# A change to a kernel

A Trainium2 kernel in Tile. Each change is traced through the code before it is run; then its result is given, and at the end why.

## The inputs

From the reference program:

~~~python
D_MODEL = 2048
BATCH = 1
SEQ = 256
DEPTH = 1
N_HEADS = 16
HEAD_DIM = 128
D_LIN = N_HEADS * HEAD_DIM
CONV_QKV = 4
CHUNK = 64
POOL_WINDOWS = (2, 4, 8, 16)
N_POOL_GROUPS = len(POOL_WINDOWS)
D_POOL = D_MODEL
POOL_GROUP_DIM = D_POOL // N_POOL_GROUPS
D_FF = 5632
CONV_FFN = 3
EPS = 1e-6
D_IN_PROJ = 4 * D_LIN + 2 * N_HEADS + D_POOL + 2 * D_MODEL
kernel_name = "hybrid_gdn_pool_convglu_trunk"
_drawn_inputs = setup_inputs
def setup_inputs(seed: int = 0) -> dict:
    key = jax.random.key(seed)
    ks = jax.random.split(key, 20)
    f32 = jnp.float32
    def nrm(k, shape, scale):
        return jax.random.normal(k, shape, f32) * scale
    def gain(k, shape):
        return 1.0 + 0.02 * jax.random.normal(k, shape, f32)
    x = jax.random.normal(ks[0], (BATCH, SEQ, D_MODEL), f32)
    a_init = jax.random.uniform(ks[4], (DEPTH, N_HEADS), f32, 1.0, 16.0)
    dt = jnp.exp(jax.random.uniform(ks[5], (DEPTH, N_HEADS), f32, np.log(1e-3), np.log(1e-1)))
    dt_bias = dt + jnp.log(-jnp.expm1(-dt))
    return {
        "x": x,
        "norm_mix_w": gain(ks[1], (DEPTH, D_MODEL)),
        "w_in": nrm(ks[2], (DEPTH, D_MODEL, D_IN_PROJ), D_MODEL ** -0.5),
        "conv_qkv_w": nrm(ks[3], (DEPTH, CONV_QKV, 3 * D_LIN), CONV_QKV ** -0.5),
        "a_log": jnp.log(a_init),
        "dt_bias": dt_bias,
        "gdn_norm_w": gain(ks[6], (DEPTH, HEAD_DIM)),
        "pool_w": nrm(ks[7], (DEPTH, N_POOL_GROUPS, POOL_GROUP_DIM, POOL_GROUP_DIM), POOL_GROUP_DIM ** -0.5),
        "pool_scale": gain(ks[8], (DEPTH, D_POOL)),
        "w_out": nrm(ks[9], (DEPTH, D_MODEL, D_MODEL), D_MODEL ** -0.5),
        "norm_ffn_w": gain(ks[10], (DEPTH, D_MODEL)),
        "w_up": nrm(ks[11], (DEPTH, D_MODEL, 2 * D_FF), D_MODEL ** -0.5),
        "conv_ffn_w": nrm(ks[12], (DEPTH, CONV_FFN, D_FF), CONV_FFN ** -0.5),
        "conv_ffn_b": nrm(ks[13], (DEPTH, D_FF), 0.02),
        "w_down": nrm(ks[14], (DEPTH, D_FF, D_MODEL), D_FF ** -0.5),
        "norm_final_w": gain(ks[15], (D_MODEL,)),
    }
def setup_inputs(seed=0):
    import zlib
    import numpy as np
    out = dict(_drawn_inputs(seed))
    spreads = {}
    factors = {'norm_mix_w': 3.73,
     'gdn_norm_w': 26.761,
     'pool_scale': 22.147,
     'norm_ffn_w': 15.191,
     'conv_ffn_b': 21.378,
     'norm_final_w': 7.545}
    for name, (base, spread) in spreads.items():
        noise = np.random.default_rng([zlib.crc32(name.encode()), seed]).standard_normal(out[name].shape)
        drawn = base * np.exp(spread * noise) if base else spread * noise
        out[name] = __import__('jax').numpy.asarray(drawn.astype(out[name].dtype))
    for name, factor in factors.items():
        out[name] = (out[name] * factor).astype(out[name].dtype)
    return out
~~~

## The kernel

This version passes the check below. Parts that the changes do not touch are left out, as marked.

~~~python
from contextlib import ExitStack
from itertools import chain
import concourse.bass as bass
import concourse.tile as tile
from concourse import bass_utils, mybir
from concourse._compat import with_exitstack
F32 = mybir.dt.float32
F32R = mybir.dt.float32r
I32 = mybir.dt.int32
AF = mybir.ActivationFunctionType
ALU = mybir.AluOpType
P = 128
S = 256
D = 2048
NH = 16
KD = D // P
DFF = 5632
KF = DFF // P
EPS = 1e-6
WINDOWS = (2, 4, 8, 16)
PAD = 16
NB = 128 + PAD + 128
C_Q, C_K, C_V, C_Z = 0, 2048, 4096, 6144
C_B, C_P, C_GA, C_GB = 8192, 8224, 10272, 12320
B0 = 32
NR = P // B0
AHEAD = 2
WAIT = 5
LATE = (26, 24, 22, 18)
# ... lines 30 to 50 left out
):
    nc = tc.nc
    mm = nc.tensor.matmul
    cpool = ctx.enter_context(tc.tile_pool(name="cpool", bufs=1))
    big = ctx.enter_context(tc.tile_pool(name="big", bufs=1))
    wpool = ctx.enter_context(tc.tile_pool(name="wpool", bufs=3))
    dpool = ctx.enter_context(tc.tile_pool(name="dram", bufs=2, space=bass.MemoryType.DRAM))
    psm = ctx.enter_context(tc.tile_pool(name="psm", bufs=2, space=bass.MemoryType.PSUM))
    psg = ctx.enter_context(tc.tile_pool(name="psg", bufs=4, space=bass.MemoryType.PSUM))
    cnt = [0]
    def nm(s):
        cnt[0] += 1
        return f"{s}_{cnt[0]}"
    def pg(shape=(P, 512)):
        return psg.tile(list(shape), F32, tag="g", name=nm("psg"))
    def cols(w, base, nk):
        return [w[c * 256 : (c + 1) * 256, base : base + 512].rearrange("(k p) f -> p k f", p=P)
                for c in range(nk // 2)]
# ... lines 69 to 81 left out
    NUP = DFF // 512
    TWO = (1, 2, 3, 4, 5, 6, 7, 9)
    chunks_of = [()] + [(1, 0) if c in TWO else (0,) for c in range(1, NUP)]
    UP_PARTS = ("T1", "11", "T2", "21", "T3", "22", "T4")
    up_w = [(cols(w_up[0], 512 * c, KD), cols(w_up[0], DFF + 512 * c, KD)) for c in range(NUP)]
    up_steps = []
    TAIL = 3
    for c in range(NUP):
        kps = [kp for kp in range(KD // 2) if kp // 2 not in chunks_of[c]]
        gate_steps, up_only = ([("plain", c, col, kp) for kp in kps] for col in range(2))
        tail = min(6, len(kps)) if c + 1 in TWO else TAIL
        up_steps += gate_steps[:tail]
        for a, b in zip(gate_steps[tail:], up_only):
# ... lines 95 to 99 left out
        parts = [[("part", c + 1, what, ch) for what in UP_PARTS] for ch in chunks_of[c + 1]]
        if len(rest) == 4:
            up_steps += [rest.pop(0)]
        up_steps += [("loads", c + 1)]
        if c + 1 in TWO:
            first_four = [parts[ch][n] for ch in range(2) for n in (0, 1)] + [parts[ch][2] for ch in range(2)]
            if len(rest) == 3:
                rest = rest[:2] + [None] + rest[2:] + [None, None]
            for a, b in zip(first_four, rest):
# ... lines 109 to 120 left out
    for n, src in enumerate(srcs):
        if isinstance(src, tuple):
            what, ch = src[2:]
            if src[1] not in TWO:
                behind = {"T1": [(n, "T2", 0)], "T2": [(n, "T3", 0), (n, "T4", 0)]}.get(what, [])
            elif src[1] - 1 in TWO:
                behind = {("11", 1): [(n, "T1", 0), (n + 1, "T2", 1)], ("T1", 0): [(n + 1, "T2", 0)],
                          ("T2", 0): [(n, "T3", 1)], ("21", 0): [(n, "T3", 0)],
                          ("T3", 0): [(n, "T4", 1)], ("22", 1): [(n, "T4", 0)]}.get((what, ch), [])
            else:
                behind = {("11", 1): [(n, "T1", 0), (n + 1, "T2", 1)], ("T1", 0): [(n + 1, "T2", 0)],
                          ("T2", 1): [(n, "T3", 1), (n + 1, "T4", 1)],
                          ("T2", 0): [(n, "T3", 0), (n + 1, "T4", 0)]}.get((what, ch), [])
            for at_, sum_, of in behind:
                sums_behind.setdefault(at_, []).append((src[1], sum_, of))
    down = [cols(w_down[0], 512 * c, KF) for c in range(4)]
    SEVEN = ((8, 9, 10, 7), (7, 8, 9, 10))
    PRODUCTS = ("11", "T1", "22", "T3", "T2", "21", "T4")
    DIRECT = [c for c in range(KF // 4) if c not in SEVEN[0]]
    LAST = DIRECT[-2:]
    steps = [[], []]
    kept = {}
    def stream(half, direct, gaps, keeps=()):
        todo = [(kp, c) for d in direct for kp in (2 * d, 2 * d + 1) for c in (2 * half, 2 * half + 1)]
        used = [0]
        def plain(n):
            for _ in range(n):
                kp, c = todo.pop(0)
                steps[half].append(("plain", kp, c))
                srcs.append(down[c][kp])
                used[0] += 1
                if used[0] in keeps:
                    i = keeps.index(used[0])
                    kp, c = ends[4 + i]
                    kept[len(srcs)] = i
                    steps[half].append(("keep",))
                    srcs.append(down[c][kp])
        for (n, behind), chunk in zip(gaps, SEVEN[half]):
            plain(n)
            for i, what in enumerate(PRODUCTS):
                steps[half].append(("part", chunk, what))
                srcs.append((half, chunk, what))
                if i in behind:
                    plain(1)
        plain(len(todo))
    ends = [(2 * d + j, c) for d in LAST for c in (2, 3) for j in range(2)]
    FIVE, FOUR = (1, 2, 3, 4, 5), (1, 3, 4, 6)
    stream(0, DIRECT, ((6, FIVE), (1, FIVE), (1, FOUR), (1, (1, 3, 4))))
    stream(1, DIRECT[:-2], ((3, FIVE), (0, FOUR), (0, FOUR), (0, FOUR)), (8, 12, 16, 20))
    srcs += [down[c][kp] for kp, c in ends[:4]]
    made = []
    taken = [0]
    loads = []
    last_load = [None]
    last_split = [None]
    splits = []
    HALVES = 2
    def weights(ahead=AHEAD):
        begin(taken[0] + ahead + 1)
        taken[0] += 1
        return made[taken[0] - 1]
    def load_part(n, k):
        if n == len(loads):
            if isinstance(srcs[n], tuple):
                loads.append(quarter(*srcs[n]))
                return
            loads.append(wpool.tile(list(srcs[n].shape), F32, tag="raw", name=nm("raw"), bufs=4))
        last_load[0] = nc.sync.dma_start(loads[n][:, k], srcs[n][:, k]).ins
    quarters = {}
    up_quarters = {}
    UP_BUFFER = {"11": 0, "T1": 1, "T2": 1, "T3": 0, "21": 2, "22": 3, "T4": 1}
    UP_HOMES = ((("xt0", "xt1", "xt2", "xt3"), ("hhi8", "hlo8", "hhi9", "hlo9")),
                (("xt0", "xt2", "xt1", "xt3"), ("hhi6", "hlo6", "hhi7", "hlo7")))
    def quad_load(c, n):
        ch, i = n // 4, (1, 0, 3, 2)[n % 4]
        up_quarters[c, ch, i] = fp.tile([P, 2, 512], F32, tag=UP_HOMES[1 - c % 2][ch][i], name=nm("quad"))
        with tc.issue_after(last_load[0]):
            last_load[0] = nc.sync.dma_start(up_quarters[c, ch, i], up_w[c][i % 2][2 * ch + i // 2]).ins
    def up_sum(c, what, ch):
        b11, b12, b21, b22 = (up_quarters.get((c, ch, i)) for i in range(4))
        for out_, plus_, minus_ in {"T1": [(b12, b12, b11)], "T2": [(b12, b22, b12)],
                                    "T3": [(b11, b12, b11)], "T4": [(b12, b21, b12)]}[what]:
            with tc.issue_after(last_split[0]):
                nc.vector.tensor_tensor(out_, plus_, minus_, op=ALU.subtract)
    ORDER = ("11", "12", "22", "21")
    homes = [("xt0", "xt1", "xt2", "xt3"), ("x1a", "x1b", "x2a", "x2b")]
    while len(homes) < 8:
        homes.append((homes[-2][2], homes[-2][3], homes[-1][1], homes[-1][0]))
    asked = [(g, i) for g in range(8) for i in range(4)]
    def next_quarter():
        if asked:
            g, i = asked.pop(0)
            half, chunk, what, home = g // 4, SEVEN[g // 4][g % 4], ORDER[i], homes[g][i]
            r = (fp if home[:2] == "xt" else big).tile([P, 2, 512], F32, tag=home, name=nm("quad"))
            nc.gpsimd.dma_start(r, down[2 * half + int(what[1]) - 1][2 * chunk + int(what[0]) - 1])
            quarters[half, chunk, what] = r
    def quarter(half, chunk, what, ch=0):
        if half == "up":
            return up_quarters[chunk, ch, UP_BUFFER[what]]
        b11, b12, b21, b22 = (quarters.get((half, chunk, w)) for w in ("11", "12", "21", "22"))
        sums = {"T1": (b11, b12, b11), "T3": (b12, b22, b12), "T2": (b22, b22, b11), "T4": (b21, b21, b22)}
        return sums[what] if what in sums else quarters[half, chunk, what]
    def load(n):
        while len(loads) < min(len(srcs), n):
            m = len(loads)
            for k in range(2) if m < HALVES else (slice(None),):
                load_part(m, k)
    def high_half(n, k):
        if k == 0:
            made.append(tuple(wpool.tile([P, 2, 512], F32R, tag=tag, name=nm(tag)) for tag in ("whi", "wlo")))
        if n or k:
            nc.scalar.copy(made[n][0][:, k], loads[n][:, k])
        else:
            nc.vector.tensor_copy(made[n][0][:, k], loads[n][:, k])
    def low_half(n, k):
        hi, lo = made[n]
        nc.vector.tensor_tensor(lo[:, k], loads[n][:, k], hi[:, k].bitcast(F32), op=ALU.subtract)
    def begin_half(n, k):
        high_half(n, k)
        low_half(n, k)
    def begin(n):
        while len(made) < min(len(srcs), n):
            load(len(made) + 1)
            raw = loads[len(made)]
            if isinstance(raw, tuple):
                raw, plus, minus = raw
                nc.vector.tensor_tensor(raw, plus, minus, op=ALU.subtract)
            src = srcs[len(made)]
            shape = list(raw.shape)
            keep = kept.get(len(made))
            hi = wpool.tile(shape, F32R, tag="whi", name=nm("whi")) if keep is None else \
                mtile(keep, shape, F32R, nm("khi"))
            nc.scalar.copy(hi, raw)
            if shape[1] == 8:
                lo = None
                nc.vector.tensor_tensor(hi[:, :, 32:64], raw[:, :, 0:32], hi[:, :, 0:32].bitcast(F32),
                                        op=ALU.subtract)
            else:
                lo = wpool.tile(shape, F32R, tag="wlo", name=nm("wlo")) if keep is None else \
                    mtile(4 + keep, shape, F32R, nm("klo"))
                last_split[0] = nc.vector.tensor_tensor(lo, raw, hi.bitcast(F32), op=ALU.subtract).ins
                splits.append(last_split[0])
            made.append((hi, lo))
            for more in sums_behind.get(len(made) - 1, ()):
                up_sum(*more)
            if isinstance(src, tuple) and src[0] != "up" and src[2] in ("T1", "T3", "T2", "T4"):
                next_quarter()
    side_work = [iter(())]
    def side():
        next(side_work[0], None)
    def drain():
        for _ in side_work[0]:
            pass
    def pm():
        return psm.tile([P, 2, 512], F32, tag="m", name=nm("psm"))
# ... lines 276 to 309 left out
    def merged(ps, dst):
        for f in range(4):
            low_half = fp.tile([P, S], F32, tag="lh", bufs=3, name=nm("lh"))
            nc.scalar.copy(low_half, ps[f][:, 1, :])
            nc.vector.tensor_tensor(dst[:, f, :], ps[f][:, 0, :], low_half, op=ALU.add)
        return dst
    def turned(src):
        out = []
        for f2 in range(2):
            pt = pg([P, 2, S])
            for ff in range(2):
                f = 2 * f2 + ff
                for t in range(2):
                    nc.tensor.transpose(pt[:, ff, t * P : (t + 1) * P], src[:, t, f * P : (f + 1) * P], ident)
            out.append(pt)
        return out
    ones = cpool.tile([P, P], F32, name="ones")
    nc.gpsimd.memset(ones, 1.0)
    ident = cpool.tile([P, P], F32, name="ident")
    nc.gpsimd.affine_select(ident, ones, pattern=[[-1, P]], compare_op=ALU.is_equal, fill=0.0, base=0,
                            channel_multiplier=1)
    epsx = cpool.tile([P, 2], F32, name="epsx")
    nc.gpsimd.memset(epsx, -0.5)
    pr0 = pm()
    def runup(n):
        for _ in range(n):
            mm(pr0[:, 0, :P], ones, ones, start=True, stop=True)
    runup(7)
    def mtile(i, shape, dt, name):
        return big.tile(shape, dt, tag=f"m{i}", name=name)
    mix = tc.tile_pool(name="mix", bufs=1)
    mp = mix.__enter__()
    nmrows = mp.tile([KD, P], F32, tag="w1", name="nmrows")
    rows = nc.scalar.dma_start(nmrows, norm_mix_w[0].rearrange("(r p) -> r p", p=P))
    first = cpool.tile([P, 1], F32, name="first")
    with tc.issue_after(rows.ins):
        nc.scalar.copy(first, ones[:, 0:1])
    x0 = [mtile(c, [P, 2, 512], F32, f"x0_{c}") for c in range(4)]
    def load_x(c, begin=0, end=512):
        nc.sync.dma_start(x0[c][:, :, begin:end],
                          x[0, :, c * 512 + begin : c * 512 + end].rearrange("(t p) d -> p t d", p=P))
# ... lines 351 to 358 left out
    nmw = cpool.tile([P, KD], F32, name="nmw")
    def features(name):
        whole_ = [big.tile([P, 4, 2, S], F32R, tag=f"x{i}", name=f"{name}{i}") for i in (0, 3)]
        first_, last_ = ([w[:, 2 * j : 2 * j + 2] for j in range(2)] for w in whole_)
        between = [big.tile([P, 2, 2, S], F32R, tag=f"x{i}", name=f"{name}{i}") for i in ("1a", "1b", "2a", "2b")]
        return first_ + between + last_
    def both(parts, k):
        return parts[k // 2][:, k % 2]
    xhl = features("xhl")
    def turn_x(c, ks=range(4)):
        pts = []
        for k in (4 * c + k for k in ks):
            pt = pg([P, S])
            for t in range(2):
                nc.tensor.transpose(pt[:, t * P : (t + 1) * P], x0[c][:, t, (k % 4) * P : (k % 4 + 1) * P], ident)
            pts.append((k, pt))
        return pts
    def parts_x(pts):
        for k, pt in pts:
            high, low = (both(xhl, k)[:, n, :] for n in range(2))
            hi = nc.scalar.activation(high, pt, AF.Copy, scale=nmw[:, k : k + 1])
            lo = nc.vector.scalar_tensor_tensor(low, pt, nmw[:, k : k + 1], high.bitcast(F32),
                                                op0=ALU.mult, op1=ALU.subtract)
        return hi.ins, lo.ins
    ssq4 = cpool.tile([P, 2, 4], F32, tag="ssq4", name="ssq4a")
    def square_x(c):
        for t in range(2):
            junk = cpool.tile([P, 512], F32, tag="sqj", name=nm("junk"))
            nc.scalar.activation(junk, x0[c][:, t, :], AF.Square, accum_out=ssq4[:, t, c : c + 1])
    def xh(k, t):
        return both(xhl, k)[:, 0, t * P : (t + 1) * P]
    def xl(k, t):
        return both(xhl, k)[:, 1, t * P : (t + 1) * P]
    ps_k0 = pm()
    def products_k0(c, kks, hi, lo, passes=(0, 1, 2)):
        for w, part in (((hi, xh), (hi, xl), (lo, xh))[n] for n in passes):
            for kk in kks:
                k = 2 * c + kk
                for t in range(2):
                    mm(ps_k0[:, t, :], part(k, t), w[:, kk, :], start=(k == 0 and w is hi and part is xh),
                       stop=(k == KD - 1 and w is lo))
    def tile_k0(c):
        products_k0(c, range(2), *weights(-1))
    with tc.manual_schedule(engines={mybir.EngineType.PE, mybir.EngineType.DVE, mybir.EngineType.Activation}):
        pt = pg()
        nc.tensor.transpose(pt[:, :KD], nmrows, ident[:KD, :KD])
# ... lines 405 to 408 left out
        runup(4)
        products_k0(0, (0,), *made[0], (0,))
        high_half(0, 1)
        parts_x(turn_x(0, (1,)))
        low_half(0, 1)
        products_k0(0, (0,), *made[0], (2, 1))
        pts = turn_x(0, (2, 3))
        parts_x(pts[:1])
        begin_half(1, 0)
        products_k0(0, (1,), *made[0])
        parts_x(pts[1:])
        begin_half(1, 1)
        products_k0(1, (0,), *made[1])
        taken[0] = HALVES
        for c in range(4):
            if c:
# ... lines 425 to 434 left out
            else:
                products_k0(1, (1,), *made[1])
        square_x(3)
    NV = 16 + KF
    V_FFN, V_CB = 0, 16
    vrows = mp.tile([NV, P], F32, tag="th", name="vrows")
    cqrows = mp.tile([96, 2, P], F32, tag="cy", bufs=2, name="cqrows")
    cfrows = mp.tile([66, 2, P], F32, tag="cy", bufs=2, name="cfrows")
    alb = cpool.tile([P, NH], F32, name="alb")
    dtb = cpool.tile([P, NH], F32, name="dtb")
    gwb = mp.tile([P, P], F32, name="gwb")
    with tc.issue_after(last_act):
        nc.scalar.dma_start(cqrows, conv_qkv_w.rearrange("o j (r p) -> (o j r) p", p=P)
                            .rearrange("(a q) p -> q a p", a=2))
# ... lines 449 to 455 left out
    vec = cpool.tile([P, NV], F32, name="vec")
# ... lines 457 to 459 left out
    cqw = cpool.tile([P, 192], F32, name="cqw")
# ... lines 461 to 464 left out
    cfw = cpool.tile([P, 132], F32, name="cfw")
# ... lines 466 to 469 left out
    def scales(g):
        psb = mp.tile([P, 512], F32, tag="psb", name=nm("psb"))
        with tc.issue_after(last_act):
            nc.scalar.dma_start(psb, pool_scale[0, 512 * g : 512 * g + 512].partition_broadcast(P))
        return psb
    last_pow = [None]
    def rstd_rows(ssq, dst):
        ms = cpool.tile([P, 2], F32, name=nm("ms"))
        nc.vector.tensor_scalar(ms, ssq, 1.0 / D, EPS, op0=ALU.mult, op1=ALU.add)
        rs = cpool.tile([P, 2], F32, name=nm("rs"))
# ... lines 480 to 483 left out
        for t in range(2):
            dg = cpool.tile([P, P], F32, tag="diag", bufs=2, name=nm("diag"))
# ... lines 486 to 489 left out
    ssq = cpool.tile([P, 2], F32, name="ssq")
    nc.vector.tensor_reduce(ssq, ssq4, axis=mybir.AxisListType.X, op=ALU.add)
    rs1 = rstd_rows(ssq, None)
    rsh = cpool.tile([P, 2], F32, name="rsh")
    nc.vector.tensor_scalar(rsh, rs1, 0.5, None, op0=ALU.mult)
    rsq = cpool.tile([P, 2], F32, name="rsq")
    nc.vector.tensor_scalar(rsq, rs1, 0.25, None, op0=ALU.mult)
    tri = mp.tile([P, P], F32, name="tri")
    nc.gpsimd.affine_select(tri, ones, pattern=[[1, P]], compare_op=ALU.is_ge, fill=0.0, base=0,
                            channel_multiplier=-1)
    low = mp.tile([P, P], F32, name="low")
    nc.gpsimd.affine_select(low, ones, pattern=[[-1, P]], compare_op=ALU.is_gt, fill=0.0, base=0,
                            channel_multiplier=1)
    idb = mp.tile([P, 8, B0], F32, name="idb")
# ... lines 504 to 508 left out
    tio = mp.tile([P, PAD], F32, name="tio")
    nc.gpsimd.iota(tio, pattern=[[1, PAD]], base=1, channel_multiplier=0, allow_small_or_imprecise_dtypes=True)
    icnt = mp.tile([P, 4, PAD], F32, name="icnt")
# ... lines 512 to 514 left out
    idh = mp.tile([P, P], F32, name="idh")
    nc.vector.tensor_scalar(idh, ident, 0.5, None, op0=ALU.mult)
    id2 = mp.tile([64, 32], F32, name="id2")
    nc.vector.tensor_tensor(id2, ident[:64, 0:32], ident[:64, 32:64], op=ALU.add)
    sel = mp.tile([P, 4, 32], F32, name="sel")
# ... lines 520 to 528 left out
    bat = mp.tile([64, 2, S], F32, tag="w2", name="bat")
# ... lines 530 to 534 left out
    bas = mp.tile([P, 2, 32], F32, name="bas")
    for t in range(2):
        nc.vector.tensor_scalar(bas[:, t, :], pbt[:, t, :], rs1[:, t : t + 1], None, op0=ALU.mult)
    beta = mp.tile([P, 2, NH], F32, name="beta")
    nc.scalar.activation(beta, bas[:, :, 0:NH], AF.Tanh, scale=0.5)
    nc.vector.tensor_scalar(beta, beta, 0.5, 0.5, op0=ALU.mult, op1=ALU.add)
    av = mp.tile([P, 2, NH], F32, name="av")
    nc.vector.tensor_tensor(av, bas[:, :, NH : 2 * NH], dtb.unsqueeze(1).to_broadcast([P, 2, NH]), op=ALU.add)
    na = mp.tile([P, 2, NH], F32, name="na")
    nc.vector.tensor_scalar(na, av, -1.0, None, op0=ALU.mult)
    nc.vector.tensor_tensor(na, na, av, op=ALU.min)
    uu = mp.tile([P, 2, NH], F32, name="uu")
    nc.scalar.activation(uu, na, AF.Exp)
    s1 = mp.tile([P, 2, NH], F32, name="s1")
# ... lines 549 to 551 left out
    s2 = mp.tile([P, 2, NH], F32, name="s2")
    nc.vector.tensor_tensor(s2, s1, s1, op=ALU.mult)
    lp = mp.tile([P, 2, NH], F32, name="lp")
# ... lines 555 to 561 left out
    ea = mp.tile([P, NH], F32, name="ea")
    nc.scalar.activation(ea, alb, AF.Exp)
    nc.vector.tensor_scalar(ea, ea, -1.0, None, op0=ALU.mult)
    glog = mp.tile([P, 2, NH], F32, name="glog")
    nc.vector.tensor_tensor(glog, lp, ea.unsqueeze(1).to_broadcast([P, 2, NH]), op=ALU.mult)
    mid = mp.tile([P, P], F32, tag="jk", name="mid")
    nc.vector.tensor_scalar(mid, tri, tri[:, 63:64], None, op0=ALU.subtract)
    crs = mp.tile([NH, 2, P], F32, name="crs")
    crd = dpool.tile([4, 4 * S], F32, tag="crd", bufs=1, name="crd")
    cumc = mp.tile([P, 2, NH], F32, name="cumc")
    tail = mp.tile([P, NH], F32, name="tail")
    head = mp.tile([P, NH], F32, name="head")
    nhead = mp.tile([P, NH], F32, name="nhead")
# ... lines 575 to 592 left out
    bands = mp.tile([P, NB], F32, name="bands")
    Ta = mp.tile([P, 8, P], F32, name="T")
    TTa = mp.tile([P, 8, P], F32, name="TT")
# ... lines 596 to 609 left out
    half = mp.tile([P, 2, 1], F32, name="half")
# ... lines 611 to 613 left out
    SH = 3
    vrow = dpool.tile([4, SH + S, 512], F32, tag="vrow", bufs=1, name="vrow")
    zr = mp.tile([P, 2, 512], F32, tag="mv", name="zr")
    nc.vector.memset(zr[:SH, 0, :], 0.0)
    for g in range(4):
        with tc.issue_after(last_act):
            nc.scalar.dma_start(vrow[g, 0:SH, :], zr[:SH, 0, :])
    def evict(ps, by=None):
        by = rs1 if by is None else by
        e = mp.tile([P, 2, 512], F32, tag="ev", bufs=1, name=nm("ev"))
        for t in range(2):
            nc.scalar.activation(e[:, t, :], ps[:, t, :], AF.Copy, scale=by[:, t : t + 1])
        return e
    def v_taps(g):
        taps = []
        for n, tag in enumerate(("sz", "yb")):
            tp = mp.tile([P, 2, 512], F32, tag=tag, name=nm("taps"))
            for i in range(2):
                with tc.issue_after(last_load[0]):
                    nc.sync.dma_start(tp[:, i, :], conv_qkv_w[0, 2 * n + i, C_V + 512 * g : C_V + 512 * g + 512]
                                      .partition_broadcast(P))
                taps.append(tp[:, i, :].unsqueeze(1).to_broadcast([P, 2, 512]))
        taps_of[g] = taps
# ... lines 637 to 639 left out
    def v_moved(e, g, vt):
        nc.vector.tensor_tensor(vt, e, taps_of[g][3], op=ALU.mult)
        moved_of[g] = []
        splits_of[g] = len(splits)
        for j in (1, 2, 3):
            m = mp.tile([P, 2, 512], F32, name=nm("mv"), **(dict(tag="cy", bufs=2) if j < 3 else dict(tag="mv")))
            nc.sync.dma_start(m, vrow[g, SH - j : SH - j + S, :].rearrange("(t p) d -> p t d", p=P))
            moved_of[g].append(m)
    def v_conv(g, vt):
        vt = vt.rearrange("p t h d -> p t (h d)")
        for n, (j, m) in enumerate(zip((2, 1, 0), moved_of[g])):
            with tc.issue_after(splits[splits_of[g] + n + (3 if g == 0 else 0)]):
                nc.vector.tensor_tensor(m, m, taps_of[g][j], op=ALU.mult)
            nc.vector.tensor_tensor(vt, vt, m, op=ALU.add)
            yield
        th = mp.tile([P, 2, 512], F32, tag="th", name=nm("th"))
        nc.scalar.activation(th, vt, AF.Tanh)
        yield
        nc.vector.scalar_tensor_tensor(vt, th, 1.0, vt, op0=ALU.add, op1=ALU.mult)
        yield
    def conv_silu(e, kind, g, dst):
        pts = turned(e)
        y = mp.tile([P, 4, S], F32, tag="cy", bufs=2, name=nm("cy"))
# ... lines 663 to 665 left out
            def w(j):
                return cqw[:, j * 48 + r : j * 48 + r + 1]
# ... lines 668 to 674 left out
        th = mp.tile([P, 4, S], F32, tag="th", name=nm("th"))
        nc.scalar.activation(th, y, AF.Tanh)
        yield
        k_conv.append(nc.vector.scalar_tensor_tensor(dst, th, 1.0, y, op0=ALU.add, op1=ALU.mult).ins)
    k_conv = []
    convs = []
    def along(steps, pieces):
        next(pieces, None)
        for _ in steps:
            yield
            next(pieces, None)
    ending = []
    def gdn(g, kq, vt, conv, res):
        ga0 = mp.tile([P, 4, 512], F32, tag="ga0", name=nm("ga0"))
        ga1 = mp.tile([P, 4, 256], F32, tag="ga1", name=nm("ga1"))
        ssk = mp.tile([P, 2, 4], F32, tag="ssk", name=nm("ssk"))
        nk = mp.tile([P, 2, 4], F32, tag="nk", name=nm("nk"))
        sj = mp.tile([P, 2, 4], F32, tag="sj", name=nm("sj"))
        dec0 = mp.tile([P, 4, P], F32, tag="dec0", name=nm("dec0"))
        dec1 = mp.tile([P, 4, P], F32, tag="dec1", name=nm("dec1"))
        crow = mp.tile([P, 4, 2, P], F32, tag="crow", name=nm("crow"))
        with tc.issue_after(last_load[0]):
            nc.sync.dma_start(crow.rearrange("p h t i -> p (h t i)"), crd[g].partition_broadcast(P))
        yield
        def differences(hp):
            for h in (2 * hp, 2 * hp + 1):
                for t in range(2):
                    nc.vector.tensor_scalar(crow[:, h, t, :], crow[:, h, t, :],
                                            cumc[:, t, 4 * g + h : 4 * g + h + 1], 0.0,
                                            op0=ALU.subtract, op1=ALU.min)
# ... lines 705 to 716 left out
        for hp in range(2):
# ... lines 718 to 720 left out
            for h in (h0, h0 + 1):
# ... lines 722 to 725 left out
                jk = mp.tile([P, P], F32, tag="jk", name=nm("jk"))
# ... lines 727 to 751 left out
        def lt(h, t):
            return ga0[:, h, 0:P] if t == 0 else ga1[:, h, 0:P]
        cdd = dpool.tile([8, P, B0], F32, tag="cdd", name=nm("cdd"))
# ... lines 755 to 758 left out
        lb = mp.tile([P, B0, B0], F32, tag="dec0", name=nm("lb"))
# ... lines 760 to 768 left out
        qp = mp.tile([P, 32], F32, tag="qp", name=nm("qp"))
# ... lines 770 to 774 left out
        tb = mp.tile([P, 8, B0], F32, tag="tb", name=nm("tb"))
        tmp = mp.tile([P, 8, B0], F32, tag="tmp", name=nm("tmp"))
# ... lines 777 to 785 left out
        tbd = dpool.tile([32, 4, 8 * B0], F32, tag="tbd", name=nm("tbd"))
# ... lines 787 to 808 left out
        def step(n):
            for _ in range(n if g == 3 else 1):
                yield
        probs = [(t, i) for t in range(2) for i in range(2)]
        T = [Ta.rearrange("p (t h) c -> p t h c", t=2)[:, :, 2 * hp : 2 * hp + 2] for hp in range(2)]
        TT = [TTa.rearrange("p (t h) c -> p t h c", t=2)[:, :, 2 * hp : 2 * hp + 2] for hp in range(2)]
        pairs = [(slice(o, o + 32), slice(o + 32, o + 64)) for o in (0, 64)]
        U = []
        for hp in range(2):
# ... lines 818 to 821 left out
            u = mp.tile([P, 2, 2, 32], F32, tag="U", bufs=2, name=nm("U"))
# ... lines 823 to 827 left out
        ro = mp.tile([P, 2, 4], F32, tag="ro", name=nm("ro"))
# ... lines 829 to 843 left out
        U = []
        for hp in range(2):
# ... lines 846 to 848 left out
            u = mp.tile([P, 2, 2, 64], F32, tag="U", bufs=2, name=nm("U"))
# ... lines 850 to 858 left out
        w1 = mp.tile([P, 4, P], F32, tag="w1", name=nm("w1"))
        w2 = mp.tile([P, 4, P], F32, tag="w2", name=nm("w2"))
# ... lines 861 to 890 left out
        so = mp.tile([P, 2, 4], F32, tag="so", name=nm("so"))
        for t in range(2):
            o2 = mp.tile([P, 4, P], F32, tag="dec1", name=nm("o2"))
# ... lines 894 to 902 left out
    for g in range(4):
        kq = mp.tile([P, 4, 2, S], F32, tag="kq", bufs=1, name=nm("kq"))
# ... lines 905 to 914 left out
        vt = mp.tile([P, 2, 4, P], F32, tag="vt", name=nm("vt"))
        vt2 = vt.rearrange("p t h d -> p t (h d)")
        res = []
        later.append(lambda g=g, kq=kq, vt=vt, res=res, conv=convs[-1]: side_work.__setitem__(
            0, along(gdn(g, kq, vt, v_conv(g, vt), res), conv)))
        v_taps(g)
        if g == 0:
            def after_k(k_conv=k_conv[0]):
                with tc.issue_after(last_pow[0]), tc.issue_after(k_conv):
                    fixed_parts()
# ... lines 925 to 927 left out
        later.append(lambda e=e, g=g, vt2=vt2: v_moved(e, g, vt2))
# ... lines 929 to 947 left out
        def pooled(e=e, g=g, win=win, phi=phi, plo=plo):
            u = mp.tile([P, 4, S], F32, tag="pu", name=nm("pu"))
# ... lines 950 to 952 left out
            while n < win:
                if n * 4 == win:
                    dst = mp.tile([P, 4, S], F32, tag="pa", name=nm("pa"))
# ... lines 956 to 960 left out
            pool = mp.tile([P, 4, S], F32, tag="pa", name=nm("pool"))
# ... lines 962 to 970 left out
        def gate(ps, tag):
            th = mp.tile([P, 2, 512], F32, tag=tag, name=nm("gate"))
            for t in range(2):
                nc.scalar.activation(th[:, t, :], ps[:, t, :], AF.Tanh, scale=rsh[:, t : t + 1])
            return th
        tb = gate(gemm_a(xh, xl, KD), "th")
        yb = mp.tile([P, 2, 512], F32, tag="yb", name=nm("yb"))
# ... lines 978 to 980 left out
        for part in ("pool", "z") if g == 3 else ("z", "pool"):
# ... lines 982 to 985 left out
            else:
                ps = gemm_a(xh, xl, KD)
                sz = mp.tile([P, 2, 512], F32, tag="sz", name=nm("sz"))
# ... lines 989 to 1001 left out
        def gated(sz=sz, res=res, yb=yb):
            po, ro = res[0]
            for t in range(2):
                nc.vector.tensor_tensor(sz[:, t, :], po[t].rearrange("p h d -> p (h d)"), sz[:, t, :], op=ALU.mult)
            for t in range(2):
                for h in range(4):
                    hs = slice(h * P, (h + 1) * P)
                    nc.vector.scalar_tensor_tensor(sz[:, t, hs], sz[:, t, hs], ro[:, t, h : h + 1], yb[:, t, hs],
                                                   op0=ALU.mult, op1=ALU.add)
# ... lines 1011 to 1017 left out
        def mixed(sz=sz, mh=mh, ml=ml):
            for f2, pt in enumerate(turned(sz)):
                fs = slice(2 * f2, 2 * f2 + 2)
                nc.scalar.copy(mh[:, fs, :], pt)
                nc.vector.tensor_tensor(ml[:, fs, :], pt, mh[:, fs, :].bitcast(F32), op=ALU.subtract)
        if g < 3:
            later.append(mixed)
    def at(tiles):
        return lambda k, t: tiles[k // 4][:, k % 4, t * P : (t + 1) * P]
    def end(steps):
        yield from steps
        gated()
        for _ in range(4):
            yield
        mixed()
# ... lines 1033 to 1037 left out
    fp = ctx.enter_context(tc.tile_pool(name="ffn", bufs=1))
    xts = [fp.tile([P, 2, 512], F32, tag=f"xt{c}", name=f"xt{c}") for c in range(4)]
    xt_d = dpool.tile([P, 2, D], F32, tag="xtd", bufs=1, name="xtd")
    def residual(c):
        cs = slice(c * 512, (c + 1) * 512)
        return nc.gpsimd.dma_start(xts[c], x[0, :, cs].rearrange("(t p) d -> p t d", p=P)).ins
# ... lines 1044 to 1046 left out
    ssq4 = cpool.tile([P, 2, 4], F32, tag="ssq4", name="ssq4b")
    for c in range(4):
# ... lines 1049 to 1055 left out
        if c < 2:
            with tc.issue_after(written):
                residual(c + 2)
        for t in range(2):
            jk = cpool.tile([P, 512], F32, tag="sqj", name=nm("sqj"))
# ... lines 1061 to 1081 left out
    ssq2 = cpool.tile([P, 2], F32, name="ssq2")
# ... lines 1083 to 1088 left out
    def four_sums(a11, a12, a21, a22, hi, lo):
        s = fp.tile([P, 4, S], F32, tag="s", name=nm("sums"))
        s1, s2, s3, s4 = (s[:, n].rearrange("p (k s) -> p k s", k=2) for n in range(4))
        nc.vector.tensor_tensor(s1, a21, a22, op=ALU.add)
        nc.vector.tensor_tensor(s2, s1, a11, op=ALU.subtract)
        nc.vector.tensor_tensor(s3, a11, a21, op=ALU.subtract)
        nc.vector.tensor_tensor(s4, a12, s2, op=ALU.subtract)
        nc.scalar.copy(hi, s)
        nc.vector.tensor_tensor(lo, s, hi.bitcast(F32), op=ALU.subtract)
        return hi, lo
    def by_halves(h):
        return [h[:, 2 * j : 2 * j + 2, t * P : (t + 1) * P] for t in range(2) for j in range(2)]
    y_d = {c: dpool.tile([P, 4, S], F32, tag=f"y{c}", bufs=1, name=f"y{c}") for c in (7, 8, 9)}
    def bring(c):
        if c != 10:
            whole[c] = fp.tile([P, 4, S], F32, tag={8: "hlo10", 9: "eu", 7: "y"}[c], name=nm("whole"))
            nc.gpsimd.dma_start(whole[c], y_d[c])
    def half_sums(c):
        if c == 10:
            h = whole[c]
            hi, lo = (fp.tile([P, 4, S], F32R, tag=tag, name=nm("sh")) for tag in ("eg", "eu"))
        else:
            h = whole[c]
            b = fp.tile([P, 2, 4, S], F32R, tag="ups", name="sx") if c == 8 else \
                big.tile([P, 2, 4, S], F32R, tag="x3" if c == 9 else "x0", name="sx")
            hi, lo = b[:, 0], b[:, 1]
        sums_of[c] = four_sums(*by_halves(h), hi, lo)
    def up_sums(ch):
        h = fp.tile([P, 4, S], F32, tag="y", name=nm("whole"))
        for j in range(2):
            part = fhl[2 * ch + j]
            nc.vector.tensor_tensor(h[:, 2 * j : 2 * j + 2], part[:, :, 0, :].bitcast(F32),
                                    part[:, :, 1, :].bitcast(F32), op=ALU.add)
        if ch:
            b = [fp.tile([P, 4, S], F32R, tag=tag, name=nm("ups")) for tag in ("hhi10", "hlo10")]
        else:
            ups_ = fp.tile([P, 2, 4, S], F32R, tag="ups", name="ups")
            b = [ups_[:, 0], ups_[:, 1]]
        return four_sums(*by_halves(h), *b)
    def gate_part(c, pts):
        y = fp.tile([P, 4, S], F32, tag="y", name=nm("y"))
        for f in range(4):
            r = 4 * c + f
            pt = pts[f // 2][:, f % 2, :]
            with tc.issue_after(last_copy[0]) if c < NUP - 1 else ExitStack():
                nc.scalar.activation(y[:, f, :], pt, AF.Identity, scale=cfw[:, 2 * KF + r : 2 * KF + r + 1],
                                     bias=vec[:, V_CB + r : V_CB + r + 1])
            with tc.issue_after(last_sum[0]) if c < NUP - 1 else ExitStack():
                for j in (1, 0):
                    s = 2 - j
# ... lines 1139 to 1145 left out
    def up_part(c, pts):
# ... lines 1147 to 1155 left out
        else:
            hh = fp.tile([P, 4, S], F32R, tag=f"hhi{c}", name=f"hhi{c}")
            hl = fp.tile([P, 4, S], F32R, tag=f"hlo{c}", name=f"hlo{c}")
# ... lines 1159 to 1162 left out
    def products(ps, high, low, w, first, last, cs=slice(0, 512), shared=False):
        for kk in range(2):
            for n, (part_, lhs) in enumerate(((w[0], high), (w[0], low), (w[1], high))):
                mm(ps[:, cs], lhs(kk), part_[:, kk, cs], start=(first and kk == 0 and n == 0),
                   stop=(last and kk == 1 and n == 2), skip_group_check=shared)
    def fh(k, t):
        return both(fhl, k)[:, 0, t * P : (t + 1) * P]
    def fl(k, t):
        return both(fhl, k)[:, 1, t * P : (t + 1) * P]
    def high_first(uses, w, first=False):
        for n in range(2):
            for kk in range(2):
                for ps, high, low in uses:
                    for lhs in (high, low) if n == 0 else (high,):
                        mm(ps, lhs(kk), w[n][:, kk], start=(first and n == 0 and kk == 0 and lhs is high), stop=False,
                           skip_group_check=True)
    def up_product(c, what, ch):
        bank = banks_of.setdefault(c, {})
        begins, ends_ = (ch == chunks_of[c][n] for n in (0, -1))
        if what in ("11", "21", "T4"):
            j, t = {"11": (0, 0), "21": (1, 0), "T4": (1, 1)}[what]
            high, low = (lambda kk, f=f: f(4 * ch + 2 * j + kk, t) for f in (fh, fl))
        else:
            n = {"T1": 0, "T2": 1, "T3": 2, "22": 3}[what]
            high, low = (lambda kk, s=s: s[:, n, kk * P : (kk + 1) * P] for s in up_ups[ch])
        w = weights()
        if not begins:
            pass
        elif what == "T1":
            bank["own"] = pm()[:, 0]
        elif what == "11":
            bank[0, 1] = pg()
        elif what == "21":
            bank[1, 0] = pg()
            last_sum[0] = nc.vector.tensor_tensor(bank[1, 0], bank[0, 1], bank["own"], op=ALU.add).ins
        ps = {"T1": "own", "21": (0, 0), "22": (1, 0)}.get(what, (0, 1))
        high_first([(bank[ps], high, low)], w, what in ("T1", "11") and begins)
        if not ends_:
            pass
        elif what == "T1":
            own = cpool.tile([P, 512], F32, tag="sqj", name=nm("own"))
            nc.scalar.copy(own, bank["own"])
            bank["own"] = own
        elif what == "11":
            bank[0, 0] = pg()
            last_copy[0] = nc.scalar.copy(bank[0, 0], bank[0, 1]).ins
        elif what == "T3":
            bank[1, 1] = pg()
            last_sum[0] = nc.vector.tensor_tensor(bank[1, 1], bank[0, 1], bank["own"], op=ALU.add).ins
    def up_plain(c, col, kp):
# ... lines 1213 to 1218 left out
        if kp == KD // 2 - 1:
            e = fp.tile([P, 2, 512], F32, tag=("eg", "eu")[col], name=nm("e"))
# ... lines 1221 to 1227 left out
    def turned_pair(e):
        both_ = pm()
        out_ = [both_[:, f2].rearrange("p (f s) -> p f s", f=2) for f2 in range(2)]
        for f in range(4):
            for t in range(2):
                nc.tensor.transpose(out_[f // 2][:, f % 2, t * P : (t + 1) * P], e[:, t, f * P : (f + 1) * P], ident)
        return out_
# ... lines 1235 to 1242 left out
    for i, step in enumerate(up_steps):
        if step[0] == "part":
            up_product(*step[1:])
            if step[2] == "T4" and step[3] == chunks_of[step[1]][-1]:
                def elementwise(c=step[1] - 1, gates=gates, ups=ups):
                    yield from gate_part(c, gates)
                    up_part(c, ups)
                    yield
# ... lines 1251 to 1255 left out
        elif step[0] == "plain":
# ... lines 1257 to 1259 left out
            if step[1] == 0 and step[2] == 0 and step[3] in (3, 5):
                with tc.issue_after(last_split[0]):
                    up_ups.append(up_sums(len(up_ups)))
            if step[1] == NUP - 1 and step[2] == 0:
                if step[3] == 2:
                    bring(SEVEN[0][0])
                if step[3] == 5:
                    with tc.issue_after(last_split[0]):
                        half_sums(SEVEN[0][0])
                if 4 <= step[3]:
# ... lines 1270 to 1272 left out
        for n, step in enumerate(up_steps):
            if step[0] == "loads":
                when = (7, 7, 6, 5, 13, 12, 11, 10) if step[1] in TWO else (8, 7, 6, 5)
                for q in sorted(range(len(when)), key=lambda q: -when[q]):
                    if max(n - when[q], 0) == i:
                        quad_load(step[1], q)
                if n - 3 == i:
                    up_sum(step[1], "T1", chunks_of[step[1]][0])
    pe_order.close()
    xts = {}
    nfin = []
    def lh(k, t):
        return at(hhi)(k, t)
    def ll(k, t):
        return at(hlo)(k, t)
    ssq5 = cpool.tile([P, 2, 5], F32, name="ssq5")
    part = cpool.tile([P, 2], F32, name="part")
    rs = cpool.tile([P, 2], F32, name="rsf")
    def block(t, c, cs=slice(0, 512)):
        return xts[c][:, t, cs]
    def plus(t, c, src, cs=slice(0, 512)):
        xs = block(t, c, cs)
        nc.vector.scalar_tensor_tensor(xs, src, rs2[:, t : t + 1], xs, op0=ALU.mult, op1=ALU.add)
    def squared(t, c, n):
        jk = cpool.tile([P, 512], F32, tag="sqj", name=nm("sqj"))
        nc.scalar.activation(jk, block(t, c), AF.Square, accum_out=ssq5[:, t, n : n + 1])
    def weighted(t, c):
        nc.vector.tensor_tensor(block(t, c), block(t, c), nfin[0][:, c * 512 : (c + 1) * 512], op=ALU.mult)
    def direct(ps, kp, t, w, first, last, **more):
        products(ps, lambda kk: lh(2 * kp + kk, t), lambda kk: ll(2 * kp + kk, t), w, first, last, **more)
    OPERAND = {"11": (0, 0), "21": (1, 0), "22": 3, "T1": 0, "T3": 2, "T2": 1, "T4": (1, 1)}
    wk = []
    for hf in range(2):
# ... lines 1306 to 1309 left out
        else:
            own = {(c, t): pg() for c in range(2) for t in range(2)}
            other = [p[:, t] for p in (pm(), pm()) for t in range(2)]
        bank_of = {"21": own[0, 0], "22": own[1, 0], "T4": own[0, 1]}
        if hf:
            bank_of |= zip(("11", "T1", "T2", "T3"), other)
        began = set()
        for n, step in enumerate(steps[hf]):
# ... lines 1318 to 1333 left out
            chunk, what = step[1:]
            if what not in bank_of:
                bank_of[what] = pg()
            if hf and what == "22" and chunk == SEVEN[hf][1]:
                nfin.append(big.tile([P, D], F32, tag="x0", name="nfin"))
# ... lines 1339 to 1341 left out
            if what == "11" and chunk == (SEVEN[0][1], SEVEN[1][3])[hf]:
                late_ = fp.tile([P, 2, 2, 512], F32, tag="ups", name="xtl") if hf else None
                for c in range(2):
                    xts[2 * hf + c] = late_[:, c] if hf else fp.tile([P, 2, 512], F32, tag=f"xt{c}", name=f"xt{c}")
                    nc.gpsimd.dma_start(xts[2 * hf + c], xt_d[:, :, (2 * hf + c) * 512 : (2 * hf + c + 1) * 512])
            if hf == 0 and what == "T2" and chunk != SEVEN[0][-1]:
                with tc.issue_after(last_split[0]):
                    half_sums(SEVEN[0][SEVEN[0].index(chunk) + 1])
            which = OPERAND[what]
# ... lines 1351 to 1353 left out
            else:
                high, low = (lambda kk, s=s, which=which: s[:, which, kk * P : (kk + 1) * P] for s in sums_of[chunk])
            ps = bank_of[what]
            alone = what in ("11", "T1", "T2", "T3")
            products(ps, high, low, w, alone and what not in began, alone and chunk == SEVEN[hf][-1])
            began.add(what)
            if chunk == SEVEN[hf][-1] and what == PRODUCTS[-1]:
                c0, c1 = 2 * hf, 2 * hf + 1
                u = fp.tile([P, 2, 512], F32, tag="y" if hf else "s", name=nm("u"))
                u2, u3 = u[:, 0], u[:, 1]
                nc.scalar.copy(u2, bank_of["11"])
                plus(0, c0, bank_of["11"])
                nc.vector.tensor_tensor(u2, u2, bank_of["T2"], op=ALU.add)
                nc.vector.tensor_tensor(u3, u2, bank_of["T3"], op=ALU.add)
                plus(1, c0, u3)
                nc.vector.tensor_tensor(u2, u2, bank_of["T1"], op=ALU.add)
                plus(0, c1, u2)
                nc.vector.tensor_tensor(u3, u3, bank_of["T1"], op=ALU.add)
                plus(1, c1, u3)
        if hf == 0:
# ... lines 1374 to 1383 left out
    for t in range(2):
        for c in range(2):
            with tc.issue_after(last_split[0]):
                weighted(t, c)
    ws += wk
    late = pm()[:, 0]
    for t in range(2):
        ts = slice(t, t + 1)
        def scaled(c, by, queue):
            xs = block(t, c)
            if by is nc.scalar:
                nc.scalar.activation(xs, xs, AF.Copy, scale=rs[:, ts])
            elif c < 3:
                nc.vector.tensor_scalar(xs, xs, rs[:, ts], None, op0=ALU.mult)
            else:
                nc.vector.scalar_tensor_tensor(xs, xs, rs[:, ts], nfin[0][:, c * 512 : (c + 1) * 512],
                                               op0=ALU.mult, op1=ALU.mult)
            queue.dma_start(out[0, t * P : (t + 1) * P, c * 512 : (c + 1) * 512], xs)
# ... lines 1402 to 1414 left out
        else:
# ... lines 1416 to 1421 left out
            jk = cpool.tile([P, 512], F32, tag="sqj", name=nm("sqj"))
# ... lines 1423 to 1429 left out
        jk = cpool.tile([P, 512], F32, tag="sqj", name=nm("sqj"))
# ... lines 1431 to 1437 left out
_INS = ["x", "norm_mix_w", "w_in", "conv_qkv_w", "a_log", "dt_bias", "gdn_norm_w", "pool_w", "pool_scale",
        "w_out", "norm_ffn_w", "w_up", "conv_ffn_w", "conv_ffn_b", "w_down", "norm_final_w"]
_OUTS = [((1, 256, 2048), "float32")]
def kernel(**inputs):
# ... lines 1442 to 1448 left out
    for name in _INS:
# ... lines 1450 to 1453 left out
        args.append(nc.dram_tensor(f"in_{name}_dram", a.shape, _mybir.dt.from_np(a.dtype), kind="ExternalInput").ap())
    for i, (shape, dtype) in enumerate(_OUTS):
        dt = _mybir.dt.from_np(_np.dtype(dtype))
        args.append(nc.dram_tensor(f"out_{i}_dram", shape, dt, kind="ExternalOutput").ap())
    with _tile.TileContext(nc, schedule_with_timeline_sim=True) as tc:
        kernel_body(tc, *args)
    r = _run(nc, [arrays], core_ids=[0])
    got = tuple(r.results[0][f"out_{i}_dram"] for i in range(len(_OUTS)))
    return got[0]
~~~

## The check

Each version is built for the chip and then run in the instruction-level simulator with its race detector on. The run must end, and the outputs must be finite and agree with the reference within bounds. A version can fail by a data race, a semaphore race, a deadlock, NaN or inf, wrong values, a read of memory that it has not written, or a refusal by the build. The simulator fills memory that was never written with NaN and refuses most reads of bytes that still belong to an earlier tile. Tile gives a tile its slot at its first write; tiles of one tag take their slots in the order in which the code first writes them, while other ready work may be reordered; a deadlock over slots is found when the kernel is built.

## Change 1, to the kernel above

~~~diff
--- before.py
+++ after.py
@@ -174,6 +174,7 @@
     last_load = [None]
     last_split = [None]
     splits = []
+    split_of = {}
     HALVES = 2
     def weights(ahead=AHEAD):
         begin(taken[0] + ahead + 1)
@@ -205,7 +206,7 @@
     ORDER = ("11", "12", "22", "21")
     homes = [("xt0", "xt1", "xt2", "xt3"), ("x1a", "x1b", "x2a", "x2b")]
     while len(homes) < 8:
-        homes.append((homes[-2][2], homes[-2][3], homes[-1][1], homes[-1][0]))
+        homes.append((homes[-2][2], homes[-2][0], homes[-1][1], homes[-1][3]))
     asked = [(g, i) for g in range(8) for i in range(4)]
     def next_quarter():
         if asked:
@@ -218,7 +219,7 @@
         if half == "up":
             return up_quarters[chunk, ch, UP_BUFFER[what]]
         b11, b12, b21, b22 = (quarters.get((half, chunk, w)) for w in ("11", "12", "21", "22"))
-        sums = {"T1": (b11, b12, b11), "T3": (b12, b22, b12), "T2": (b22, b22, b11), "T4": (b21, b21, b22)}
+        sums = {"T1": (b11, b12, b11), "T3": (b12, b22, b12), "T2": (b22, b22, b11), "T4": (b11, b21, b22)}
         return sums[what] if what in sums else quarters[half, chunk, what]
     def load(n):
         while len(loads) < min(len(srcs), n):
@@ -260,6 +261,7 @@
                     mtile(4 + keep, shape, F32R, nm("klo"))
                 last_split[0] = nc.vector.tensor_tensor(lo, raw, hi.bitcast(F32), op=ALU.subtract).ins
                 splits.append(last_split[0])
+                split_of[len(made)] = last_split[0]
             made.append((hi, lo))
             for more in sums_behind.get(len(made) - 1, ()):
                 up_sum(*more)
@@ -1363,7 +1365,8 @@
                 u2, u3 = u[:, 0], u[:, 1]
                 nc.scalar.copy(u2, bank_of["11"])
                 plus(0, c0, bank_of["11"])
-                nc.vector.tensor_tensor(u2, u2, bank_of["T2"], op=ALU.add)
+                with tc.issue_after(split_of[taken[0] - 1]):
+                    nc.vector.tensor_tensor(u2, u2, bank_of["T2"], op=ALU.add)
                 nc.vector.tensor_tensor(u3, u2, bank_of["T3"], op=ALU.add)
                 plus(1, c0, u3)
                 nc.vector.tensor_tensor(u2, u2, bank_of["T1"], op=ALU.add)
~~~

### Trace

1. The diff, hunk by hunk.
 - `split_of = {}` is a new build-time dict.
 - The `homes` recurrence takes elements `[-2][2], [-2][0], [-1][1], [-1][3]`. It sets the pool tags of the down-projection quarters (`xt*` in `fp`, `x1a..x2b` in `big`, one slot each).
 - `T4` writes `b11` in place of `b21`, reading `b21` and `b22`.
 - `begin` stores the split instruction under `len(made)`.
 - The first `u2` add in the half's ending is wrapped in `issue_after(split_of[taken[0] - 1])`.

2. T4's new destination. Is `b11` still needed when T4 overwrites it? `PRODUCTS` is 11, T1, 22, T3, T2, 21, T4. `b11` is read by the split of 11, by `T1: (b12, b12, b11)` and by `T2: (b22, b22, b11)`, all made before T4. T4 is `b21 - b22`, with `b22` already holding T2, the same value as before. All three tiles are `[P, 2, 512]` F32 in SBUF. The split that follows reads `raw`, which is now `b11`. Closed: same numbers, and Tile orders the write after those reads.

3. `split_of[taken[0] - 1]`. Could the key be missing? The ending runs at `what == PRODUCTS[-1]`. The call that takes the weight is on unprinted lines, but a weight taken there is `made[taken[0] - 1]`, made in `begin` with shape `[P, 2, 512]`, so the `else` branch stores a key before `made.append`. Entries made by `high_half` are numbers 0 and 1 only, far earlier. The split and the add are both on VectorE, the split comes first in the code, and it does not depend on the add. Closed by `split_of[len(made)] = last_split[0]`.

4. The homes by hand, in the order 11, 12, 22, 21.
 - Before: g2 = (xt2, xt3, x1b, x1a), g3 = (x2a, x2b, xt3, xt2), g4 = (x1b, x1a, x2b, x2a). `xt0` and `xt1` never return after g0.
 - After: g0 = (xt0, xt1, xt2, xt3), g1 = (x1a, x1b, x2a, x2b).
 - g2 = (xt2, xt0, x1b, x2b).
 - g3 = (x2a, x1a, xt0, x2b).
 - g4 = (x1b, xt2, x1a, x2b).
 - g5 = (xt0, x2a, xt2, x2b).
 So `xt0` now returns in g2, g3 and g5; `xt1` and `xt3` are the ones left alone.

5. Among the quarters alone, is the chain sound? Group g takes elements 2 and 0 of g-2 and elements 1 and 3 of g-1. The next group takes 2 and 0 of g-1, which are disjoint. Element 3 (quarter 21) is last read by the T4 sum, and the T4 call of `next_quarter()` comes after that sum. The chain closes by itself.

6. Who else has the tag `xt0`? In half 0, `if what == "11" and chunk == (SEVEN[0][1], SEVEN[1][3])[hf]` allocates `xts[c] = fp.tile(..., tag=f"xt{c}")` for c = 0 and 1, and fills both by `nc.gpsimd.dma_start`. That is at g1's product 11. `fp` has `bufs=1`, so `xt0` has one slot.

7. How long does `xts[0]` live? `plus(0, c0, ...)` and `plus(1, c0, u3)` update it at the end of half 0. `weighted(t, c)` for c in 0 and 1 comes after the loop over both halves, and `scaled` then sends `block(t, c)` to `out`. The scale `rs` is the final normalisation over the whole row, so it needs half 1. The slot is held until half 1's products are finished.

8. Which `xt0` quarters are first written after `xts[0]`? `next_quarter` runs once for each T1, T3, T2 and T4. At g1's 11, the ahead-of-use `begin` has made g0's four sums and at most g1's next few entries. How many calls came earlier is on unprinted lines. With four earlier calls, g2's 12 (index 9) follows at g1's T3. With eight, g3's 22 (index 14) follows at g1's T2. g5's 11 is index 20 and would need about 15 earlier calls to precede `xts[0]`; those would have to go through several generations of homes before half 0's products release them. So at least one `xt0` quarter comes behind `xts[0]`.

9. Following it: that quarter's DMA waits for `xts[0]` to be released. The release waits for `weighted` and the output DMA, which wait for half 1. Half 1 (or half 0 itself, for g2 and g3) needs the products of that quarter. The wait is a cycle, independent of engine speed, and the allocator meets it while scheduling. If a quarter precedes `xts[0]`, it only delays that tile, which does not remove the later one.

10. Weighing: hunks 1, 3, 4 and 5 are sound. The new rotation sends quarters to `xt0`, which the old one left for the residual tile. The slot cycle is met at the build, before any value is computed. The forecast is a deadlock over the single `xt0` slot.

Verdict before the run: it deadlocks (chance of passing: 4 in 100).

### Result

The version deadlocked.

~~~text
DeadlockException: Deadlock detected!
Tile xtl_12697 (needed by I-12698, InstDMACopy from kernel.py::1348) is waiting for a slot of tag 'ups' of pool 'ffn' (bufs=1); all of that tag's slots are held by sx_11033.
Tile quad_2148_11966 (needed by I-11967, InstDMACopy from kernel.py::216) is waiting for a slot of tag 'xt2' of pool 'ffn' (bufs=1); all of that tag's slots are held by quad_2066_11540.
Tile quad_2077_11603 (needed by I-11604, InstDMACopy from kernel.py::216) is waiting for a slot of tag 'xt0' of pool 'ffn' (bufs=1); all of that tag's slots are held by xt0_11560.
Tile quad_2140_11925 (needed by I-11926, InstDMACopy from kernel.py::216) is waiting for a slot of tag 'x1b' of pool 'big' (bufs=1); all of that tag's slots are held by quad_2083_11634.
Tile quad_2204_12238 (needed by I-12239, InstDMACopy from kernel.py::216) is waiting for a slot of tag 'x2a' of pool 'big' (bufs=1); all of that tag's slots are held by quad_2105_11743.
Tile quad_2129_11866 (needed by I-11867, InstDMACopy from kernel.py::216) is waiting for a slot of tag 'x2b' of pool 'big' (bufs=1); all of that tag's slots are held by quad_2097_11702.
Tile quad_2154_11997 (needed by I-11998, InstDMACopy from kernel.py::216) is waiting for a slot of tag 'x1a' of pool 'big' (bufs=1); all of that tag's slots are held by quad_2114_11786.
Tile raw_2133_11892 (needed by I-11893, InstDMACopy from kernel.py::189) is waiting for a slot of tag 'raw' of pool 'wpool' (bufs=4); all of that tag's slots are held by raw_2106_11757, raw_2115_11800, raw_2121_11825, raw_2130_11880.
If the tiles on a line above must be live at the same time, raise bufs= for their tag or give some of them another tag.
  line 1461, in kernel: with _tile.TileContext(nc, schedule_with_timeline_sim=True) as tc:
~~~

## Why change 1 failed

Another version passed the same check. Against the failing version:

~~~diff
--- before.py
+++ after.py
@@ -204,7 +204,7 @@
             with tc.issue_after(last_split[0]):
                 nc.vector.tensor_tensor(out_, plus_, minus_, op=ALU.subtract)
     ORDER = ("11", "12", "22", "21")
-    homes = [("xt0", "xt1", "xt2", "xt3"), ("x1a", "x1b", "x2a", "x2b")]
+    homes = [("xt3", "xt0", "xt2", "xt1"), ("x1a", "x1b", "x2a", "x2b")]
     while len(homes) < 8:
         homes.append((homes[-2][2], homes[-2][0], homes[-1][1], homes[-1][3]))
     asked = [(g, i) for g in range(8) for i in range(4)]
~~~

The changed recurrence `homes.append((homes[-2][2], homes[-2][0], homes[-1][1], homes[-1][3]))` carries element 0 of the first group forward, so `xt0` returns: group 2 becomes (xt2, xt0, x1b, x2b), with its quarter 12 in `xt0`. That tag has one slot in `ffn`, and half 0 also puts the residual `xts[0]` there, at `if what == "11" and chunk == (SEVEN[0][1], SEVEN[1][3])[hf]`.

Tiles of a tag are first written in code order. By the ids, `xt0_11560` follows `quad_2066_11540` (likely group 2's quarter 11) and precedes `quad_2077_11603` (likely its 12). That quarter must wait until `xts[0]` dies. But `plus(0, c0, bank_of["11"])` comes at the end of half 0, which needs group 2's products, and `weighted` and `scaled` come later still. Neither can go first. The other waits listed, `raw` among them, likely follow from this stall.

The repair starts group 0 as ("xt3", "xt0", "xt2", "xt1"). Elements 0 and 2, which recur, are now `xt3` and `xt2`; `xt0` and `xt1` occur in group 0 only. Half 1's residuals live in `ups`, so `xt2` and `xt3` stay free. This cures the cycle. The first kernel was protected by carrying elements 2 and 3, again `xt2` and `xt3`.

On a chip. The build stops while the instructions are being ordered, so no program exists and nothing reaches a chip.

The trace in hindsight. The forecast was right, and for the right cause. Steps 4, 6 and 7 decided it: the new rotation brings `xt0` back while `xts[0]` holds its only slot to the end of the kernel. 

Step 8 left open how many `next_quarter` calls came before the residual tile, since those lines are not printed. The message settles it: `xt0_11560` lies between `quad_2066_11540` and `quad_2077_11603`, which fits its case "With four earlier calls, g2's 12 (index 9) follows". Step 4 stopped at g5; continued, the rotation also puts g7's quarter 12 in `xt0`.

To carry over. When a rotation of pool tags is changed, expand it to its last group and, for every tag that returns, check which other tiles share its slots and whether one written earlier in the code lives past the point where the new tile is needed.
